# A change to a kernel

A Trainium2 kernel in raw Bass. Each change is traced through the code before it is run; then its result is given, and at the end why.

## The inputs

From the reference program:

~~~python
D_MODEL = 1024
BATCH = 1
SEQ = 256
DEPTH = 1
HEAD_DIM = 64
N_Q_HEADS = 8
N_KV_HEADS = 2
Q_PER_KV = N_Q_HEADS // N_KV_HEADS
ATTN_WIDTH = N_Q_HEADS * HEAD_DIM
KV_WIDTH = N_KV_HEADS * HEAD_DIM
WINDOW = 128
ATTN_BLOCK = WINDOW
ROPE_THETA = 10000.0
CONV_WIDTH = D_MODEL - ATTN_WIDTH
CONV_K = 3
IN_PROJ_WIDTH = ATTN_WIDTH + 2 * KV_WIDTH + 3 * CONV_WIDTH
SPLITS = (ATTN_WIDTH, ATTN_WIDTH + KV_WIDTH, ATTN_WIDTH + 2 * KV_WIDTH,
          ATTN_WIDTH + 2 * KV_WIDTH + CONV_WIDTH, ATTN_WIDTH + 2 * KV_WIDTH + 2 * CONV_WIDTH)
PEER_HEADS = 8
PEER_KEYS = 128
PEER_EXPERTS = PEER_KEYS * PEER_KEYS
PEER_TOPK = 16
PEER_QDIM = 256
PEER_HALF = PEER_QDIM // 2
PEER_CHUNK = 128
N_MOD = 6
EPS = 1e-6
NEG = -1e30
N_META = 16
S5_WIDTH = D_MODEL // 2
S5_GROUP = 16
S5_GROUPS = S5_WIDTH // S5_GROUP
S5_STATE = 64
DT_MIN = 1e-3
DT_MAX = 1e-1
M_HEADS = 4
M_DK = D_MODEL // 8
M_DV = D_MODEL // 4
M_QK_WIDTH = M_HEADS * M_DK
M_V_WIDTH = M_HEADS * M_DV
M_CHUNK = 64
def setup_inputs(seed=0):
    out = dict(first_inputs(seed))
    for name, value in second_inputs(seed + 1).items():
        if name != "x":
            out[name + "_2"] = value
    return out
def setup_inputs(seed=0):
    import zlib
    import numpy as np
    out = dict(_drawn_inputs(seed))
    spreads = {}
    factors = {'norm1_g': 6.857,
     'q_norm_g': 8.0,
     'k_norm_g': 8.0,
     'sinks': 64.0,
     'attn_out_g': 8.0,
     'conv_out_g': 8.0,
     'norm2_g': 8.0,
     'peer_wq': 3.906,
     'peer_subkeys': 3.933,
     'peer_u': 4.337,
     'peer_v': 3.873,
     'qk_conv_b_2': 8.0,
     's5_lambda_re_2': 64.0,
     's5_lambda_im_2': 58.248,
     's5_log_dt_2': 60.952,
     's5_b_re_2': 64.0,
     's5_b_im_2': 64.0,
     's5_c_re_2': 64.0,
     's5_c_im_2': 64.0,
     'm_norm_g_2': 7.803,
     'ln1_b_2': 2.681,
     'b_up_2': 4.607,
     'ln2_b_2': 2.759}
    for name, (base, spread) in spreads.items():
        noise = np.random.default_rng([zlib.crc32(name.encode()), seed]).standard_normal(out[name].shape)
        drawn = base * np.exp(spread * noise) if base else spread * noise
        out[name] = __import__('jax').numpy.asarray(drawn.astype(out[name].dtype))
    for name, factor in factors.items():
        out[name] = (out[name] * factor).astype(out[name].dtype)
    return out
~~~

## The kernel

This version passes the check below. Parts that the changes do not touch are left out, as marked.

~~~python
from contextlib import ExitStack
import math
import numpy as np
import concourse.bass as bass
from concourse import mybir
ALU = mybir.AluOpType
ACT = mybir.ActivationFunctionType
F32 = mybir.dt.float32
U32 = mybir.dt.uint32
I32 = mybir.dt.int32
X = mybir.AxisListType.X
P = 128
D = 1024
KD = D // P
SEQ = 256
TT = SEQ // P
# ... lines 17 to 23 left out
CW = D - AW
# ... lines 25 to 34 left out
FF = 4 * D
ALPHA = 2.0 ** 0.25
LOWEST = -3.0e38
TWO_PI = 2.0 * math.pi
C1 = 6.28125
C2 = float(np.float32(np.round((TWO_PI - C1) * 2.0 ** 22) / 2.0 ** 22))
C3 = TWO_PI - C1 - C2
PI_IN = 3.1415925
RING = 3
# ... lines 44 to 49 stand in the diff
ROUTE = 2 * TOPK
EXPERTS = HEADS * TOPK
H2_BANK = (6, 0)
SUM_BANK = 2
TURN_H2 = 8
WQB_AT = {9: 0, 11: 1, 13: 2, 15: 3, 30: 4, 32: 5, 34: 6, 36: 7}
WQ_AT = {17: 8, 20: 9, 23: 10, 26: 11, 40: 12, 43: 13, 46: 14, 49: 15}
SCORE_AT = {28: [(2, 0), (2, 1)], 38: [(0, 1), (1, 1)], 51: [(3, 0), (3, 1)]}
ADA_AT = {54: 10, 58: 11}
# ... lines 59 to 66 left out
def plan():
    chunks, groups, lasts = [], [], []
    def add(name, w, c, n, k0=0, kt=KD, gs=(), last=None):
# ... lines 70 to 99 left out
    by_tile = [(nm + str(t), m) for t in range(TT) for nm in ("u", "q2", "k2") for m in range(4)]
    for nm, c in (("u", U0), ("q2", Q0), ("k2", K0)):
        add("in2", "w_in_2", c, 512, gs=by_tile if nm == "k2" else [])
# ... lines 103 to 107 left out
    for n in range(2):
        add("glu", "s5_w_glu_2", D * n, D, kt=4, gs=[("glu", 4 * n + i) for i in range(4)])
# ... lines 110 to 113 left out
    for n in range(8):
        add("up", "w_up_2", 512 * n, 512, gs=[("up", 4 * n + m) for m in range(4)])
    for n in range(8):
        add("down", "w_down_2", 0, D, k0=4 * n, kt=4, gs=[])
    return chunks, groups, lasts
CHUNKS, GROUPS, LASTS = plan()
LAST_USE = {i: last for i, last in enumerate(LASTS) if last}
FRONT = 1 + max(i for i, last in enumerate(LASTS) if last == ("out1", 1))
SLOT = [c % (RING + 1) if c < FRONT else (c - 1) % RING for c in range(len(CHUNKS))]
TURN = [SLOT[:c].count(SLOT[c]) for c in range(len(CHUNKS))]
BEFORE = [max((b for b in range(c) if SLOT[b] == SLOT[c]), default=None) for c in range(len(CHUNKS))]
LAST_ADA = max(i for i, c in enumerate(CHUNKS) if c[0] == "ada")
for _i, _nm in enumerate(("u1", "q21", "k21")):
# ... lines 127 to 132 left out
GROUP_BANK, GROUP_USE = {}, {}
# ... lines 134 to 143 left out
def build(nc, T, out):
    with ExitStack() as ctx:
        def sb(name, shape, dt=F32):
            return ctx.enter_context(nc.sbuf_tensor(name, shape, dt))
        def sem(name):
            return ctx.enter_context(nc.semaphore(name))
# ... lines 150 to 155 left out
        xres = sb("xres", [P, TT, D])
        featT = sb("featT", [P, KD, LEN])
        hbuf = sb("hbuf", [P, TT, D])
        modr = sb("modr", [P, 6 * D])
        wk = sb("work", [P, 8704])
        G = sb("gathered", [P, GW * D])
        vec = sb("vectors", [P, 4 * D])
# ... lines 163 to 176 left out
        bn = sb("bn", [P, TT, 2, 6])
# ... lines 178 to 189 left out
        psum = ctx.enter_context(nc.psum_tensor("psum", [P, 8, 512], F32))
# ... lines 191 to 193 left out
        hp = G[:, 0:1032].rearrange("p (m n) -> p m n", m=CT)
        qkv = G[:, 1032:2568].rearrange("p (t n) -> p t n", t=TT)
        qkr = G[:, 2568:3848].rearrange("p (t n) -> p t n", t=TT)
        S = G[:, 3848:4872].rearrange("p (j k) -> p j k", j=QPK)
        pT = G[:, 4872:5896].rearrange("p (b j q) -> p b j q", b=2, j=QPK)
        qT = G[:, 5896:6920].rearrange("p (t j q) -> p t j q", t=TT, j=QPK)
        attn = G[:, 6920:7944].rearrange("p (t n) -> p t n", t=TT)
        slots = [ring[:, _s, :] for _s in range(RING)] + [G[:, 8192:12288]]
# ... lines 202 to 207 left out
        ada_part = vec[:, 2816:3840].rearrange("p (s n) -> p s n", s=2)
        rp = wk[:, 2304:3584].rearrange("p (n a b) -> p n a b", n=2, b=HD // 2)
        A1, A2, attn_g = vec[:, 0:D], vec[:, D:2 * D], vec[:, 2 * D:2 * D + AW]
        qg, kg = vec[:, 2560:2624], vec[:, 2624:2688]
        sinks = vec[:, 2688:2696]
        shift1, scale1, gate1, shift2, scale2, gate2 = (modr[:, D * i:D * (i + 1)] for i in range(6))
# ... lines 214 to 228 left out
        rows = G[:, :].rearrange("p (s n) -> p s n", s=NU + NV)
        u_rows, v_rows = rows[:, 0:NU, :], rows[:, NU:NU + NV, :]
        h2_rows = [psum[:, b:b + 2, :].rearrange("p b n -> p (b n)") for b in H2_BANK]
        diag = modr[:, 0:D].rearrange("p (s n) -> p s n", s=8)
        peer_out = modr[:, D:2 * D]
        ln0_g, ln0_b = vec[:, 0:D], vec[:, D:2 * D]
# ... lines 235 to 247 left out
        turn_a = modr[:, 4248:4792].rearrange("p (s i n) -> p s i n", s=2, i=SI)
        bdT = modr[:, 0:1024].rearrange("p (s q n) -> p s q n", s=2, q=4)
        cd = modr[:, 1024:2048].rearrange("p (s i n) -> p s i n", s=2, i=SI)
        qk_in = modr[:, 2048:4248].rearrange("p (m n) -> p m n", m=8)
        gyT = uT[:, :, META:LEN]
        row_a = modr[0:MH, 4792:5608].rearrange("p (s n) -> p s n", s=3)
        meta_part = modr[:, 5632:6144]
        vtok = G[:, 0:3 * MH * (DV + 1)].rearrange("p (t h n) -> p t h n", t=3, h=MH)
        vals_of = vtok[:, :, :, 0:DV]
        otok = G[:, 3084:5132].rearrange("p (t n) -> p t n", t=TT)
        gs = G[:, 5132:7180].rearrange("p (t n) -> p t n", t=TT)
        gm = G[:, 7180:9228].rearrange("p (t n) -> p t n", t=TT)
        qkT = G[:, 9228:11404].rearrange("p (m n) -> p m n", m=8)
        row_b = G[0:MH, 11404:12220].rearrange("p (s n) -> p s n", s=3)
        num_banks = [psum[:, b:b + 2, 0:DV + 1] for b in (6, 4)]
        QW = 4 * LEN
        s5t = [wk[:, QW * i:QW * (i + 1)].rearrange("p (i n) -> p i n", i=4) for i in range(8)]
        PT = wk[:, 0:3072].rearrange("p (b h n) -> p b h n", b=3, h=MH)
        hm = wk[:, 3072:5120].rearrange("p (t n) -> p t n", t=TT)
        tmp2 = wk[:, 5120:7168].rearrange("p (t n) -> p t n", t=TT)
        ffT = wk[:, 0:8192].rearrange("p (k n) -> p k n", k=FF // P)
# ... lines 269 to 274 stand in the diff
        turned = sem("turned")
        turn_read = sem("turn_read")
        u_full = [sem(f"u_full{i}") for i in range(NU)]
        v_full = [sem(f"v_full{i}") for i in range(NV)]
        S_ = {}
        def flag(name):
            if name not in S_:
                S_[name] = sem(name)
            return S_[name]
# ... lines 284 to 286 left out
        def bank_of(name, i):
            return psum[:, GROUP_BANK[(name, i)], :]
# ... lines 289 to 322 left out
        turn_no = {u: n for n, u in enumerate(turns)}
        def turn_bank(*u):
            return psum[:, 4 + turn_no[u] % 2, :]
# ... lines 326 to 329 left out
        def read_wait(eng, name, i):
            g = (name, i)
            eng.wait_ge(bank_free[GROUP_BANK[g]], GROUP_USE[g] + 1)
# ... lines 333 to 341 left out
        def _(sp):
            for c, (_, w, k0, kt, col, n) in enumerate(CHUNKS):
# ... lines 344 to 350 left out
                elif b is not None:
                    sp.wait_ge(flag("down_used"), b - (len(CHUNKS) - 8) + 1)
                dst = slots[SLOT[c]][:, 0:kt * n].rearrange("p (k n) -> p k n", k=kt)
                src = T[w].rearrange("(k p) n -> p k n", p=P)[:, k0:k0 + kt, col:col + n]
                sp.dma_start(dst, src).then_inc(ring_full[SLOT[c]], 16)
                if c == LAST_ADA + 3:
                    turn_read_wait(sp, "sc", TT - 1, 3)
                    group_wait(sp, "ada", 11)
                    for dst, name in ((ln0_g, "ln0_g_2"), (ln0_b, "ln0_b_2")):
                        sp.dma_start(dst, rowvec(name, 0, D)).then_inc(flag("in_ln0"), 16)
                    sp.dma_start(xmeta, T["meta_tokens_2"]).then_inc(flag("in_ln0"), 16)
                    sp.dma_start(bc_raw, T["s5_bc"]).then_inc(flag("in_bc"), 16)
                if c == LAST_ADA + 4:
                    sp.wait_ge(flag("h0_ready"), TT)
                    for i, lo in ((0, V0), (1, O0), (2, GS0), (3, GM0)):
                        sp.dma_start(vec[:, D * i:D * (i + 1)], rowvec("b_in_2", lo, lo + D)).then_inc(
# ... lines 367 to 372 left out
        def _(pool):
# ... lines 374 to 433 left out
            for t in range(3):
                for n in range(2):
                    read_wait(pool, "v2", 3 * n + t)
            pool.wait_ge(flag("in_bias2"), 64)
            v_bias = vec[:, 0:D].rearrange("p (h n) -> p h n", h=MH)
# ... lines 439 to 441 left out
            for i, (nm, dst) in enumerate((("o2", otok), ("gs", gs), ("gm", gm))):
                for j in range(2 * TT):
                    read_wait(pool, nm, j)
                pool.tensor_tensor(dst, dst, over(vec[:, D * (i + 1):D * (i + 2)], 1, TT),
                                   ALU.add).then_inc(flag("gate_biased"), 1)
            pool.drain()
            pool.dma_start(m_norm, rowvec("m_norm_g_2", 0, D)).then_inc(flag("in_ln1"), 16)
            pool.dma_start(ln1_g, rowvec("ln1_g_2", 0, D)).then_inc(flag("in_ln1"), 16)
            pool.dma_start(ln1_b, rowvec("ln1_b_2", 0, D)).then_inc(flag("in_ln1"), 16)
            pool.wait_ge(flag("glu_read"), 1)
            pool.dma_start(ln2_g, rowvec("ln2_g_2", 0, D)).then_inc(flag("in_ln2"), 16)
            pool.dma_start(ln2_b, rowvec("ln2_b_2", 0, D)).then_inc(flag("in_ln2"), 16)
        @block.tensor
        def _(pe):
# ... lines 456 to 460 left out
            def transpose_tile(name, t, src, rows_=P, ready=None):
                for q in range(2):
                    bank = begin_turn(name, t, q)
# ... lines 464 to 470 left out
            def next_chunk():
                c = used[0]
                used[0] += 1
                pe.wait_ge(ring_full[SLOT[c]], 16 * (TURN[c] + 1))
                kt, n = CHUNKS[c][3], CHUNKS[c][5]
                return slots[SLOT[c]][:, 0:kt * n].rearrange("p (k n) -> p k n", k=kt)
            def group(name, i, lhs, rhs, kt, m, n, mid=None):
                bank, use = GROUP_BANK[(name, i)], GROUP_USE[(name, i)]
                if use:
                    pe.wait_ge(bank_free[bank], use)
# ... lines 481 to 485 left out
                last.then_inc(bank_full[bank], 1)
# ... lines 487 to 492 left out
            def ada(i, w=None):
                w = next_chunk() if w is None else w
                bank = begin_turn("ada", i, 0)
# ... lines 496 to 551 left out
            def first_chunk(name, ready, nm):
# ... lines 553 to 555 left out
                for t in range(TT):
                    lo, hi = t * P, (t + 1) * P
                    for m in range(4):
                        bank, use = GROUP_BANK[(nm, m)], GROUP_USE[(nm, m)]
                        if t == 0:
                            pe.wait_ge(bank_free[bank], use)
# ... lines 562 to 566 left out
                        if t:
                            last.then_inc(bank_full[bank], 1)
                    if t == 0:
                        turn_read_wait(pe, name, 1, 1)
            def turn_h1(t):
                for q in range(2):
                    bank = begin_turn("h1", t, q)
# ... lines 574 to 580 left out
            def turn_rotated(t):
                pe.wait_ge(flag("rope_done"), t + 1)
                bank = begin_turn("qT", t, 0)
# ... lines 584 to 587 left out
                bank = begin_turn("kT", t, 0)
                pe.transpose(bank[:, 0:P], qkr[:, t, AW:QKW], ident[:, :]).then_inc(turned, 1)
# ... lines 590 to 600 left out
            def unit_turn(unit):
                t, s = unit // NKV, unit % NKV
                pe.wait_ge(flag("exp_done"), unit + 1)
                for b in range(t + 1):
                    bank = begin_turn("P", t, 2 * s + b)
# ... lines 606 to 652 left out
            bank = begin_turn("css", 0, 0)
# ... lines 654 to 661 left out
            def turn_attention(t):
                bank = begin_turn("m", t, 0)
# ... lines 664 to 668 left out
            def score_step(b, t):
                bank = begin_turn("sc", t, b)
# ... lines 671 to 694 left out
            for a in range(4):
                read_wait(pe, "wqa", a)
# ... lines 697 to 705 left out
            for a in range(4, 8):
                read_wait(pe, "wqa", a)
# ... lines 708 to 724 left out
            for e in range(EXPERTS):
# ... lines 726 to 737 left out
                for b, t in SCORE_AT.get(e, ()):
                    for a in range(4 * b, 4 * b + 4):
                        read_wait(pe, "wqb" if b < 2 else "wq", a)
# ... lines 741 to 746 left out
            for e in range(EXPERTS):
# ... lines 748 to 752 left out
                if e == 44:
                    in2_chunks["u"] = next_chunk()
# ... lines 755 to 757 left out
                if e == 60:
                    in2_chunks["q2"] = next_chunk()
# ... lines 760 to 763 left out
            for c in range(2):
                bank = begin_turn("bd", c, 0)
                for q in range(4):
                    last = pe.transpose(bank[:, q * P:(q + 1) * P], bd[:, c, q * P:(q + 1) * P],
                                        ident[:, :])
                last.then_inc(turned, 1)
            tile_columns("k2", 0)
            transpose_tile("h0", 1, hbuf[:, 1, :], ready=(flag("h0_ready"), 2))
            turn_read_wait(pe, "h0", 1, 1)
            def s5_in(q, i):
                if i == 0:
                    read_wait(pe, "u1", q)
# ... lines 776 to 782 left out
                for j in range(2):
                    lo = 32 * (2 * (i // 2) + j)
                    pe.matmul(psum[:, 6 + j, 0:LEN], bdT[lo:lo + 32, c, q, :], uT[lo:lo + 32, q, :],
                              start=True, stop=True).then_inc(flag("bu_full"), 1)
            def s5_out(q):
# ... lines 788 to 790 left out
                for i in range(4):
                    for c in range(2):
                        last = pe.matmul(psum[32 * i:32 * i + 32, 6, 0:SEQ], cd[:, c, 4 * q + i, :],
# ... lines 794 to 801 left out
            for m in range(4):
                by_feature("k21", m, in2_chunks["k2"], m, lo1, hi1)
# ... lines 804 to 811 left out
            def meta_parts(n, w):
                bank = begin_turn("vm", n, 0)
                for c in range(2):
                    for j in range(4):
                        last = pe.matmul(bank[32 * j:32 * j + 32, :], featT[:, 2 * j + c, 0:32],
# ... lines 817 to 821 left out
            w = next_chunk()
# ... lines 823 to 829 left out
            w = next_chunk()
# ... lines 831 to 834 left out
            w = next_chunk()
# ... lines 836 to 840 left out
            w = next_chunk()
            by_token("o2", 2, 0, w, featT, base=META)
            by_token("o2", 3, 1, w, featT, base=META)
            w = next_chunk()
# ... lines 845 to 849 left out
            w = next_chunk()
            by_token("gs", 2, 0, w, featT, base=META)
            by_token("gs", 3, 1, w, featT, base=META)
            w = next_chunk()
# ... lines 854 to 856 left out
            bank = begin_turn("ga", 0, 0)
            pe.transpose(bank[0:META, 0:MH], row_b[:, 0, 0:META], ident[0:MH, 0:MH])
            for t in range(TT):
                lo = META + t * P
                pe.transpose(bank[:, MH * (1 + t):MH * (2 + t)], row_b[:, 0, lo:lo + P],
                             ident[0:MH, 0:MH])
                last = pe.transpose(bank[:, MH * (3 + t):MH * (4 + t)], row_b[:, 2, lo:lo + P],
# ... lines 864 to 866 left out
            w = next_chunk()
            by_token("gm", 2, 0, w, featT, base=META)
            pe.wait_ge(flag("y_read"), 4)
            for h in range(MH):
                last = pe.matmul(psum[:, 6 + h // 2, (h % 2) * SEQ:(h % 2 + 1) * SEQ],
# ... lines 872 to 879 left out
            w = next_chunk()
# ... lines 881 to 883 left out
            for b in range(3):
                nr = META if b == 0 else P
                lo = 0 if b == 0 else META + (b - 1) * P
                for hh in range(2):
# ... lines 888 to 892 left out
                    for h in (2 * hh, 2 * hh + 1):
                        last = pe.matmul(psum[0:nr, 6 + n % 2, (h % 2) * SEQ + first:(h % 2 + 1) * SEQ],
# ... lines 895 to 919 left out
            w = next_chunk()
            glu(1, 0, w)
            heads_pair(2)
            heads_pair(3)
            glu(1, 1, w)
            tile_by_tile("hm", hm, "hm_ready", two_chunks("mo"))
            tile_by_tile("mix", gs, "mix_ready", two_chunks("wo"))
            first_chunk("hb", "hb_ready", "up")
            for n in range(1, 8):
# ... lines 929 to 948 stand in the diff
                act.dma_start(dst, src).then_inc(flag(name), 16)
            load(pack[:, :], T["pack"], "in_pack")
            load(xres[:, :, :], T["x"].rearrange("(t p) n -> p t n", p=P), "in_x")
            load(modr[0:1, 0:2 * D], T["ada_b"][0:2 * D].partition_broadcast(1), "in_mod")
            load(pos_i[:, :], T["positions"], "in_pos")
            load(A1[0:1, :], T["norm1_g"][0:D].partition_broadcast(1), "in_mod")
            load(qg, rowvec("q_norm_g", 0, HD), "in_vec")
            load(kg, rowvec("k_norm_g", 0, HD), "in_vec")
            load(sinks, rowvec("sinks", 0, NQ), "in_vec")
# ... lines 958 to 966 left out
            def read_turn(dst, src, *u, func=None, **kw):
                turn_wait(act, *u)
                ins = act.activation(dst, src, func, **kw) if func else act.copy(dst, src)
                ins.then_inc(turn_read, 1)
            def read_ada(i):
                at = ADA_ORDER.index(i)
# ... lines 973 to 977 left out
            for t in range(TT):
                row_root(xres[:, t, :], t, junk_a, D, "n1_sd")
# ... lines 980 to 988 left out
            def read_group(dst, name, i, n=512, m=P, func=None, **kw):
                group_wait(act, name, i)
                src = bank_of(name, i)[0:m, 0:n]
                ins = act.activation(dst, src, func, **kw) if func else act.copy(dst, src)
# ... lines 993 to 998 left out
            def head_roots(t):
                act.wait_ge(flag("qk_ss"), t + 1)
                at = slice(10 * t, 10 * t + 10)
# ... lines 1002 to 1010 left out
            load(modr[:, 2 * D:], rowvec("ada_b", 2 * D, 6 * D), "in_mod2")
            load(A2, rowvec("norm2_g", 0, D), "in_vec2")
# ... lines 1013 to 1055 left out
            def keep_rows(t):
                act.wait_ge(flag("h2_ready"), t + 1)
                act.copy(h2_rows[t], hbuf[:, t, :]).then_inc(flag("h2_kept"), 1)
# ... lines 1059 to 1068 left out
            row_root(xres[:, 0, :], 0, junk_n2, D, "n2_sd")
# ... lines 1070 to 1084 left out
            row_root(xres[:, 1, :], 1, junk_n2, D, "n2_sd")
# ... lines 1086 to 1109 left out
            def read_columns(nm, t, m):
# ... lines 1111 to 1115 left out
                at = 4 * ("u", "q2", "k2").index(nm) + m
# ... lines 1117 to 1119 left out
            for e in range(EXPERTS):
# ... lines 1121 to 1125 left out
                if e - 1 in WQ_AT:
# ... lines 1127 to 1129 left out
                    read_out(act.copy(qpT[:, :, a, :], src), "wq", a)
# ... lines 1131 to 1172 left out
            for m in range(4):
                read_columns("k2", 0, m)
            to_features("h0", 1, META + P)
            def s5_read(q, i):
                if q and i == 0:
                    act.wait_ge(flag("bu_taken"), q)
                for j in range(2):
                    act.wait_ge(flag("bu_full"), 8 * q + 2 * i + j + 1)
                    act.copy(s5t[6 + i % 2][:, 2 * (i // 2) + j, :],
                             psum[:, 6 + j, 0:LEN]).then_inc(flag("bu_read"), 1)
# ... lines 1183 to 1187 left out
            for m in range(4):
                read_columns("k2", 1, m)
# ... lines 1190 to 1197 left out
            def read_value(i):
# ... lines 1199 to 1202 left out
                read_out(act.copy(vals_of[0:m, t, 2 * n:2 * n + 2, :], src), "v2", i)
# ... lines 1204 to 1250 left out
            act.copy(gcol[0:META, 0:MH], turn_bank("ga", 0, 0)[0:META, 0:MH])
            act.copy(gcol[:, MH:5 * MH], turn_bank("ga", 0, 0)[:, MH:5 * MH]).then_inc(turn_read, 1)
# ... lines 1253 to 1265 left out
            for i, dst in enumerate((otok, gs, gm)):
                act.wait_ge(flag("gate_biased"), i + 1)
                act.activation(dst, dst, ACT.Sigmoid).then_inc(flag("gate_sig"), 1)
            def read_glu(z):
                for n in range(2):
                    for t in range(TT):
                        dst = (xres, tmp2)[z][:, t, 512 * n:512 * (n + 1)]
# ... lines 1273 to 1277 left out
                               bias=ln_eps_c).then_inc(flag("hv_sd"), 1)
            read_glu(1)
            act.drain().then_inc(flag("glu_read"), 1)
            for t in range(TT):
                to_features("hm", t, t * P)
            for t in range(TT):
                to_features("mix", t, t * P)
            for t in range(TT):
                ln_root(t, "l1")
# ... lines 1287 to 1292 stand in the diff
        def _(dve):
            def tt(o, a, b, op):
                return dve.tensor_tensor(o, a, b, op)
            def ts(o, a, s1, s2=None, op0=ALU.mult, op1=None):
                if op1 is None:
                    return dve.tensor_scalar(o, a, s1, None, op0)
                return dve.tensor_scalar(o, a, s1, s2, op0, op1)
            def stt(o, a, s, b, op0=ALU.mult, op1=ALU.add):
                return dve.scalar_tensor_tensor(out=o, in0=a, scalar=s, in1=b, op0=op0, op1=op1)
            def reduced_rest(dst, k_f, quarter=0):
                stt(dst, k_f, -C2, dst)
                dve.drain()
                stt(dst, k_f, -C3, dst)
                dve.drain()
                ts(dst, dst, 0.5 * math.pi * quarter, PI_IN, ALU.add, ALU.min)
                dve.drain()
                return ts(dst, dst, -PI_IN, None, ALU.max)
            def reduce_angle(dst, ang, k_i, k_f, quarter=0):
                ts(k_i, ang, 1.0 / TWO_PI, 0.25 * quarter, ALU.mult, ALU.add)
# ... lines 1312 to 1314 left out
                stt(dst, k_f, -C1, ang)
                dve.drain()
                return reduced_rest(dst, k_f, quarter)
# ... lines 1318 to 1332 left out
            reduce_angle(rope_t[:, 0, :, :], rope_t[:, 2, :, :], k_i, rope_t[:, 3, :, :],
                         quarter=1).then_inc(flag("rope_reduced"), 1)
            def add_mod(i):
# ... lines 1336 to 1338 left out
                sl = modr[:, 512 * i:512 * (i + 1)]
                read_out(tt(sl, sl, bank_of("ada", i), ALU.add), "ada", i)
# ... lines 1341 to 1343 left out
            dve.tensor_copy(A1, psum[:, 6:8, :].rearrange("p b n -> p (b n)"))
            dve.drain()
            for half in range(2):
                sl = slice(512 * half, 512 * (half + 1))
                group_wait(dve, "ada", 2 + half)
                read_out(stt(A1[:, sl], bank_of("ada", 2 + half), 1.0, A1[:, sl], ALU.add, ALU.mult),
                         "ada", 2 + half)
                dve.drain()
                for t in range(TT):
                    stt(hbuf[:, t, sl], xres[:, t, sl], rs[:, t:t + 1], A1[:, sl], ALU.mult, ALU.mult)
            for half in range(2):
                sl = slice(512 * half, 512 * (half + 1))
                group_wait(dve, "ada", half)
                dve.drain()
                tt(hbuf[:, 0, sl], hbuf[:, 0, sl], bank_of("ada", half), ALU.add).then_inc(
                    flag("h1_ready"), 1)
                read_out(tt(hbuf[:, 1, sl], hbuf[:, 1, sl], bank_of("ada", half), ALU.add), "ada", half)
                dve.drain().then_inc(flag("h1_ready"), 1)
            def modulated(t, gain, shift, name):
                stt(hbuf[:, t, :], xres[:, t, :], rs[:, t:t + 1], gain, ALU.mult, ALU.mult)
                dve.drain()
                tt(hbuf[:, t, :], hbuf[:, t, :], shift, ALU.add).then_inc(flag(name), 1)
            dve.wait_ge(flag("in_vec"), 16 * 3)
            dve.wait_ge(flag("rope_tab"), 1)
            for t in range(TT):
                read_wait(dve, "q1", t)
                read_wait(dve, "kv1", t)
                at = slice(10 * t, 10 * t + 10)
# ... lines 1372 to 1394 left out
                for lo, at, op in ((0, 0, ALU.subtract), (32, 10, ALU.add)):
# ... lines 1396 to 1401 left out
            def gate_convolution(m):
                read_wait(dve, "cc", m)
                group_wait(dve, "cu", m)
                sl = hp[:, m, 2:2 + SEQ]
                read_out(tt(sl, sl, bank_of("cu", m)[:, 0:SEQ], ALU.mult), "cu", m)
            def convolve():
# ... lines 1408 to 1410 left out
                for k in (1, 2):
                    dve.drain()
                    for m in range(CT):
                        stt(cy[:, m, :], hp[:, m, k:k + SEQ], w[:, k, m:m + 1], cy[:, m, :])
# ... lines 1415 to 1422 left out
            def merge_convolution(t):
                if t == 0:
                    turn_read_wait(dve, "css", 0, 0)
                cols = slice(t * P, (t + 1) * P)
                dve.reciprocal(css[:, cols], css[:, cols])
                dve.drain()
                for m in range(CT):
                    last = stt(featT[:, CT + m, cols], cy[:, m, cols], pk("conv_g")[:, m:m + 1],
                               css[:, cols], ALU.mult, ALU.mult)
                last.then_inc(flag("conv_merged"), 1)
            def attention_norm(t):
# ... lines 1434 to 1436 left out
                stt(attn[:, t, :], attn[:, t, :], rs[:, t:t + 1], attn_g, ALU.mult,
                    ALU.mult).then_inc(flag("attn_normed"), 1)
            def unit_softmax(unit):
# ... lines 1440 to 1443 left out
                sp4 = psum[:, 6:8, :].rearrange("p b (j k) -> p (b j) k", j=2)[:, :, 0:nk]
                Sv = S[:, :, 0:nk]
                stt(Sv, sp4, HD ** -0.5, over(mk, 1, QPK))
# ... lines 1447 to 1451 left out
                tt(esink, sinks[:, 4 * s:4 * s + 4], rmax, ALU.subtract)
                tt(Sv, Sv, over(rmax, 2, nk), ALU.subtract).then_inc(flag("S_shifted"), 1)
# ... lines 1454 to 1461 left out
            def unit_out(unit):
# ... lines 1463 to 1465 left out
                tt(attn[:, t, 256 * s:256 * s + 256].rearrange("p (j d) -> p j d", j=QPK),
                   psum[:, 6, 0:256].rearrange("p (j d) -> p j d", j=QPK),
# ... lines 1468 to 1496 left out
            def residual(t, n):
                i = TT * n + t
                group_wait(dve, "out1", i)
                part = junk_x[:, n, :]
                read_out(tt(part, bank_of("out1", i), gate1[:, 512 * n:512 * (n + 1)], ALU.mult),
                         "out1", i)
                dve.drain()
                sl = xres[:, t, 512 * n:512 * (n + 1)]
                return tt(sl, sl, part, ALU.add)
# ... lines 1506 to 1508 left out
            residual(0, 1).then_inc(flag("x1_ready"), 1)
# ... lines 1510 to 1514 left out
            tt(hbuf[:, 0, :], hbuf[:, 0, :], shift2, ALU.add).then_inc(flag("h2_ready"), 1)
            attention_norm(1)
            def route_piece(n, i):
# ... lines 1518 to 1560 left out
                elif i == 11:
                    tt(top[:, hs, :], top[:, hs, :], over(rsm[:, h0:h1], 2, TOPK),
                       ALU.subtract).then_inc(flag("top_shifted"), 1)
# ... lines 1564 to 1611 left out
            def variance(src, t, name, rows_=P, at=None):
# ... lines 1613 to 1617 left out
                dve.bn_aggr(mv[0:rows_, at, :], bn[0:rows_, t, :, :]).then_inc(flag(name + "_var"), 1)
# ... lines 1619 to 1626 left out
            def read_sum(t):
                summed_wait(dve, t)
                for half in range(2):
                    sl = slice(512 * half, 512 * (half + 1))
# ... lines 1631 to 1638 left out
            def first_tile_input(i):
# ... lines 1640 to 1645 left out
                elif i == 2:
                    for half in range(2):
                        dve.bn_stats(bn[:, 0, half, :], xres[:, 0, 512 * half:512 * (half + 1)])
                    dve.bn_aggr(mv[0:META, TT, :], bn[0:META, 1, :, :]).then_inc(flag("me_var"), 1)
                elif i == 3:
                    dve.bn_aggr(mv[:, 0, :], bn[:, 0, :, :]).then_inc(flag("l0_var"), 1)
# ... lines 1652 to 1660 left out
                elif i == 7:
                    stt(xmeta, xmeta, rs[0:META, 1:2], ln0_b[0:META, :]).then_inc(flag("meta_ready"), 1)
                elif i == 8:
                    stt(hbuf[:, 0, :], hbuf[:, 0, :], rs[:, 0:1], ln0_b).then_inc(flag("h0_ready"), 1)
# ... lines 1665 to 1787 left out
            for e in range(EXPERTS):
                dot_expert(e)
                if e == 0:
                    residual(1, 1).then_inc(flag("x1_ready"), 1)
# ... lines 1792 to 1820 left out
            for g in range(2):
                r = slice(64 * g, 64 * g + 64)
# ... lines 1823 to 1832 left out
            def s5_quad(q):
# ... lines 1834 to 1842 left out
                tt(zi, a, b, ALU.subtract)
# ... lines 1844 to 1852 left out
                tt(a, a, b, ALU.subtract)
# ... lines 1854 to 1858 left out
            def s5_y(q):
                dve.wait_ge(flag("y_full"), q + 1)
                stt(gyT[:, q, :], gyT[:, q, :], pk("s5_d")[:, q:q + 1],
                    psum[:, 6, 0:SEQ]).then_inc(flag("y_read"), 1)
# ... lines 1863 to 1872 left out
            stt(f, f, 0.0, l1p, ALU.min, ALU.subtract)
# ... lines 1874 to 1876 left out
            tt(ra, li, rN, ALU.subtract)
# ... lines 1878 to 1888 left out
            for m in range(4):
                read_wait(dve, "q21", m)
                read_wait(dve, "k21", m)
# ... lines 1892 to 1895 left out
            for k in range(1, 4):
                dve.drain()
                for m in range(8):
                    stt(qkT[:, m, :], qk_in[:, m, k:k + LEN], w[:, k, m:m + 1], qkT[:, m, :])
# ... lines 1900 to 1902 left out
            for b in range(3):
                nr, lo = (META, 0) if b == 0 else (P, (b - 1) * P)
                for h in range(MH):
                    src = psum[0:nr, 6 + h // 2, (h % 2) * SEQ + lo:(h % 2 + 1) * SEQ]
# ... lines 1907 to 1915 left out
            for b in (1, 2):
                sl = PT[:, b, :, (b - 1) * P:b * P]
                tt(sl, sl, over(causal[:, :], 1, MH), ALU.mult)
            dve.drain()
            n = 0
            for b in range(3):
                nr, lo = (META, 0) if b == 0 else (P, (b - 1) * P)
                for hh in range(2):
                    dve.wait_ge(flag("st_full"), n + 1)
                    src = psum[0:nr, 6 + n % 2, :].rearrange("p (h n) -> p h n", h=2)[:, :, lo:SEQ]
                    dst = PT[0:nr, b, 2 * hh:2 * hh + 2, lo:SEQ]
                    stt(dst, src, DK ** -0.5, dst, ALU.mult, ALU.mult).then_inc(flag("st_read"), 1)
# ... lines 1928 to 1934 left out
            for t in range(TT):
                for hh in range(2):
                    at = slice(MH * t + 2 * hh, MH * t + 2 * hh + 2)
# ... lines 1938 to 1941 left out
                    stt(dens[:, at], dens[:, at], -1.0, dens[:, at], ALU.mult, ALU.max)
# ... lines 1943 to 1950 left out
                    for h in (2 * hh, 2 * hh + 1):
                        dve.bn_stats(hbn[:, MH * t + h, :], h4[:, t, h, :])
# ... lines 1953 to 1957 left out
            for t in range(TT):
# ... lines 1959 to 1961 left out
                for h in range(MH):
                    i = MH * t + h
                    ts(h4[:, t, h, :], h4[:, t, h, :], hmv[:, i, 0:1], hrs[:, i:i + 1], ALU.subtract,
# ... lines 1965 to 1969 left out
            for t in range(TT):
                tt(gs[:, t, :], gs[:, t, :], xres[:, t, :], ALU.mult)
# ... lines 1972 to 1974 left out
            for t in range(TT):
                for n in range(2):
                    i = TT * n + t
                    sl = slice(512 * n, 512 * (n + 1))
                    group_wait(dve, "mo", i)
                    read_out(tt(gm[:, t, sl], gm[:, t, sl], bank_of("mo", i), ALU.mult), "mo", i)
                    dve.drain()
                    tt(gs[:, t, sl], gs[:, t, sl], gm[:, t, sl], ALU.add)
                dve.drain().then_inc(flag("mix_ready"), 1)
            def residual(src, t, half):
                sl = slice(512 * half, 512 * (half + 1))
                last = stt(xres[:, t, sl], hbuf[:, t, sl], ALPHA, src)
                dve.drain()
                dve.bn_stats(bn[:, t, half, :], xres[:, t, sl])
                return last
            for t in range(TT):
                for n in range(2):
                    i = TT * n + t
                    group_wait(dve, "wo", i)
# ... lines 1994 to 2010 stand in the diff
    import concourse.bacc as _bacc
    from concourse.bass_utils import run_bass_kernel_spmd as _run
    A = {n: np.ascontiguousarray(a) for n, a in inputs.items()}
    def cols(v, n):
        return v.reshape(n, P).T
    def state(a):
        return np.moveaxis(a.reshape((SI, P) + a.shape[2:]), 0, 1)
    b_in, w_in2 = A["b_in_2"].reshape(-1), A["w_in_2"][0]
# ... lines 2019 to 2031 left out
    host = {
        "pack": np.concatenate([given[n] for n, _ in PACK], axis=1),
        "positions": A["positions"].reshape(TT, P).T,
        "x": A["x"].reshape(SEQ, D),
# ... lines 2036 to 2056 left out
    out = nc.dram_tensor("out_0_dram", (SEQ, D), F32, kind="ExternalOutput").ap()
    build(nc, T, out)
    r = _run(nc, [arrays], core_ids=[0])
    return r.results[0]["out_0_dram"].reshape(1, SEQ, D)
~~~

## The check

Each version is built for the chip and then run in the instruction-level simulator with its race detector on. The run must end, and the outputs must be finite and agree with the reference within bounds. A version can fail by a data race, a semaphore race, a deadlock, NaN or inf, wrong values, a read of memory that it has not written, or a refusal by the build. The simulator fills memory that was never written with NaN and refuses most reads of bytes that still belong to an earlier tile.

## Change 1, to the kernel above

~~~diff
--- before.py
+++ after.py
@@ -44,6 +44,9 @@
 CHUNK = 4096
 GW = 12
 STEPS = 8
+WINOGRAD = 7
+PRODUCT_BANK = {1: 4, 2: 5, 3: 6, 5: 7, 7: 0, 6: 1, 4: 2}
+LAST_PRODUCTS = (1, 6, 2, 5, 3, 7, 4)
 NU = 5
 NV = 7
 ACC = 4
@@ -269,6 +272,10 @@
         m_norm, ln1_g, ln1_b = vec[:, 0:D], vec[:, D:2 * D], vec[:, 2 * D:3 * D]
         ln2_g, ln2_b = modr[:, 0:D], modr[:, D:2 * D]
         fin = G[:, 0:2048].rearrange("p (t n) -> p t n", t=TT)
+        ff_sum = G[:, 2048:10240].rearrange("p (c s g n) -> p c s g n", c=8, s=4, g=2)
+        first_kept, common = G[:, 10240:10752], G[:, 10752:11264]
+        down_sum = [part.rearrange("p (s g n) -> p s g n", s=4, g=2) for part in
+                    (vec[:, 0:4 * D], modr[:, 2 * D:6 * D])]
         ring_full = [sem(f"ring_full{i}") for i in range(RING + 1)]
         bank_full = [sem(f"bank_full{i}") for i in range(8)]
         bank_free = [sem(f"bank_free{i}") for i in range(8)]
@@ -929,20 +936,53 @@
                 w = next_chunk()
                 for m in range(4):
                     by_feature("up", 4 * n + m, w, m, 0, SEQ)
-            for n in range(8):
-                w = next_chunk()
+            def down_products(n, w):
+                def weights(kk, half, g):
+                    return w[:, 2 * g + kk, 512 * half:512 * (half + 1)]
+                def tokens(t, kk, g):
+                    return ffT[:, 4 * n + 2 * g + kk, t * P:(t + 1) * P]
+                def tokens_sum(i, g):
+                    return ff_sum[:, n, i - 1, g, :]
+                def weights_sum(i, g):
+                    return down_sum[n % 2][:, i - 1, g, :]
+                sides = {1: (lambda g: tokens(0, 0, g), lambda g: weights(0, 0, g)),
+                         2: (lambda g: tokens(0, 1, g), lambda g: weights(1, 0, g)),
+                         3: (lambda g: tokens_sum(4, g), lambda g: weights(1, 1, g)),
+                         4: (lambda g: tokens(1, 1, g), lambda g: weights_sum(4, g)),
+                         5: (lambda g: tokens_sum(1, g), lambda g: weights_sum(1, g)),
+                         6: (lambda g: tokens_sum(2, g), lambda g: weights_sum(2, g)),
+                         7: (lambda g: tokens_sum(3, g), lambda g: weights_sum(3, g))}
+                order = (1, 2, 3, 5, 7, 6, 4) if n < WINOGRAD - 1 else LAST_PRODUCTS
                 pe.wait_ge(flag("ff_ready"), n + 1)
-                for t in range(TT):
-                    for half in range(2):
-                        for k in range(4):
-                            last = pe.matmul(psum[:, 4 + 2 * t + half, :],
-                                             ffT[:, 4 * n + k, t * P:(t + 1) * P],
-                                             w[:, k, 512 * half:512 * (half + 1)],
-                                             start=(n == 0 and k == 0), stop=(n == 7 and k == 3))
-                        if n == 7:
-                            last.then_inc(flag("down_done"), 1)
-                if n < 7:
+                pe.wait_ge(flag("ff_summed"), n + 1)
+                for j, i in enumerate(order):
+                    if j == (3 if n < WINOGRAD - 1 else 1):
+                        pe.wait_ge(flag("down_summed"), n + 1)
+                    if n == 0 and i == 7:
+                        for m in range(4):
+                            read_wait(pe, "up", 28 + m)
+                    a, b = sides[i]
+                    for g in range(2):
+                        last = pe.matmul(psum[:, PRODUCT_BANK[i], :], a(g), b(g),
+                                         start=(n == 0 and g == 0), stop=(n == WINOGRAD - 1 and g == 1))
+                    if n == WINOGRAD - 1:
+                        last.then_inc(flag("product_full"), 1)
+                if n < WINOGRAD - 1:
                     last.then_inc(flag("down_used"), 1)
+            for n in range(WINOGRAD):
+                down_products(n, next_chunk())
+            w = next_chunk()
+            pe.wait_ge(flag("ff_ready"), 8)
+            for i, bank in enumerate((3, PRODUCT_BANK[1], PRODUCT_BANK[6], PRODUCT_BANK[2])):
+                t, half = i // 2, i % 2
+                if i:
+                    pe.wait_ge(flag("product_read"), i)
+                if i == 1:
+                    pe.wait_ge(flag("first_kept"), 1)
+                for k in range(4):
+                    last = pe.matmul(psum[:, bank, :], ffT[:, 28 + k, t * P:(t + 1) * P],
+                                     w[:, k, 512 * half:512 * (half + 1)], start=(k == 0), stop=(k == 3))
+                last.then_inc(flag("down_done"), 1)
         @block.scalar
         def _(act):
             def load(dst, src, name):
@@ -1287,6 +1327,8 @@
                 to_features("hb", t, t * P)
             for k in range(FF // P):
                 read_group(ffT[:, k, :], "up", k, n=SEQ, func=ACT.Relu, bias=pk("b_up")[:, k:k + 1])
+            act.wait_ge(flag("product_full"), 1)
+            act.copy(first_kept, psum[:, PRODUCT_BANK[1], :]).then_inc(flag("first_kept"), 1)
             for t in range(TT):
                 ln_root(t, "l2")
         @block.vector
@@ -1994,17 +2036,80 @@
                     read_out(residual(bank_of("wo", i), t, n), "wo", i)
                 variance(None, t, "l1")
                 normalise(hbuf[:, t, :], xres[:, t, :], t, ln1_g, ln1_b, "l1", "hb_ready")
-            for n in range(8):
+            def square(n):
                 read_wait(dve, "up", 4 * n + 3)
                 for m in range(3):
                     read_wait(dve, "up", 4 * n + m)
                 sl = ffT[:, 4 * n:4 * n + 4, :]
                 tt(sl, sl, sl, ALU.mult).then_inc(flag("ff_ready"), 1)
+            def sum_tokens(n):
+                k2 = ffT[:, 4 * n:4 * n + 4, :].rearrange("p (g a) (t n) -> p g a t n", a=2, t=TT)
+                a11, a12, a21, a22 = (k2[:, :, a, t, :] for t in range(TT) for a in range(2))
+                s1, s2, s3, s4 = (ff_sum[:, n, i, :, :] for i in range(4))
+                dve.drain()
+                tt(s1, a21, a22, ALU.add)
+                tt(s3, a11, a21, ALU.subtract)
+                dve.drain()
+                tt(s2, s1, a11, ALU.subtract)
+                dve.drain()
+                tt(s4, a12, s2, ALU.subtract).then_inc(flag("ff_summed"), 1)
+            def sum_weights(n):
+                c = len(CHUNKS) - 8 + n
+                dve.wait_ge(ring_full[SLOT[c]], 16 * (TURN[c] + 1))
+                if n >= 2:
+                    dve.wait_ge(flag("down_used"), n - 1)
+                w4 = slots[SLOT[c]].rearrange("p (g a h n) -> p g a h n", g=2, a=2, h=2)
+                b11, b12, b21, b22 = (w4[:, :, a, h, :] for a in range(2) for h in range(2))
+                t1, t2, t3, t4 = (down_sum[n % 2][:, i, :, :] for i in range(4))
+                tt(t1, b12, b11, ALU.subtract)
+                tt(t3, b22, b12, ALU.subtract)
+                dve.drain()
+                tt(t2, b22, t1, ALU.subtract)
+                dve.drain()
+                tt(t4, t2, b21, ALU.subtract).then_inc(flag("down_summed"), 1)
+            for n in range(7):
+                square(n)
+                sum_tokens(n)
+            dve.drain()
+            sum_weights(0)
+            square(7)
+            for n in range(1, WINOGRAD):
+                sum_weights(n)
+            def product(i):
+                dve.wait_ge(flag("product_full"), LAST_PRODUCTS.index(i) + 1)
+                return psum[:, PRODUCT_BANK[i], :]
+            def quarter(t, half):
+                return xres[:, t, 512 * half:512 * (half + 1)], hbuf[:, t, 512 * half:512 * (half + 1)]
+            (r00, h00), (r01, h01), (r10, h10), (r11, h11) = (
+                quarter(t, half) for t in range(TT) for half in range(2))
+            stt(r00, h00, ALPHA, product(1)).then_inc(flag("product_read"), 1)
+            dve.wait_ge(flag("first_kept"), 1)
+            tt(common, first_kept, product(6), ALU.add).then_inc(flag("product_read"), 1)
+            tt(r00, r00, product(2), ALU.add).then_inc(flag("product_read"), 1)
+            dve.drain()
+            stt(r01, h01, ALPHA, common)
+            stt(r11, h11, ALPHA, product(5))
+            dve.drain()
+            tt(r01, r01, product(5), ALU.add)
+            dve.drain()
+            tt(r01, r01, product(3), ALU.add)
+            tt(common, common, product(7), ALU.add)
+            dve.drain()
+            stt(r10, h10, ALPHA, common)
+            tt(r11, r11, common, ALU.add)
+            dve.drain()
+            tt(r10, r10, product(4), ALU.subtract)
             dve.wait_ge(flag("in_ln2"), 32)
             for t in range(TT):
                 for half in range(2):
-                    dve.wait_ge(flag("down_done"), 2 * t + half + 1)
-                    residual(psum[:, 4 + 2 * t + half, :], t, half)
+                    sl = slice(512 * half, 512 * (half + 1))
+                    i = 2 * t + half
+                    bank = (3, PRODUCT_BANK[1], PRODUCT_BANK[6], PRODUCT_BANK[2])[i]
+                    dve.wait_ge(flag("down_done"), i + 1)
+                    dve.drain()
+                    tt(xres[:, t, sl], xres[:, t, sl], psum[:, bank, :], ALU.add)
+                    dve.drain()
+                    dve.bn_stats(bn[:, t, half, :], xres[:, t, sl])
                 variance(None, t, "l2")
                 normalise(fin[:, t, :], xres[:, t, :], t, ln2_g, ln2_b, "l2", "fin_ready")
 def kernel(**inputs):
~~~

### Trace

1. The hunks in order.
 - Constants: `WINOGRAD = 7`, `PRODUCT_BANK` (products 1,2,3,5,7,6,4 in banks 4,5,6,7,0,1,2) and `LAST_PRODUCTS`.
 - Buffers: `ff_sum` = G 2048:10240, `first_kept` = G 10240:10752, `common` = G 10752:11264, and `down_sum` over vec 0:4096 and modr 2048:6144.
 - PE: seven chunks as seven products each, then chunk 7 as four plain groups. New semaphores are `ff_summed`, `down_summed`, `product_full`, `product_read` and `first_kept`; `down_done` is kept.
 - ACT: copies bank 4 into `first_kept`.
 - DVE: `square`, `sum_tokens`, `sum_weights`, the combination, then the last addition with `bn_stats`.

2. Shapes. `ff_sum` is 8·4·2·128 = 8192 columns, which is 10240−2048. Each `down_sum` part is 4·2·512 = 4096 columns. G has 12·1024 = 12288, so 11264 fits. A down chunk has kt=4 and n=1024, so `w4` splits 4096 as (g 2, a 2, h 2, n 512) and k = 2g+a, which agrees with `w[:, 2 * g + kk, ...]`.

3. Algebra. `a11..a22` run t outer and a inner, so a12 is token tile 0 with odd k. `b12` is a=0, half 1. S1=a21+a22, S2=S1−a11, S3=a11−a21, S4=a12−S2; T1=b12−b11, T2=b22−T1, T3=b22−b12, T4=T2−b21. The products are a11b11, a12b21, S4b22, a22T4, S1T1, S2T2 and S3T3, as `sides` has them. Outputs: r00=P1+P2; r01=P1+P6+P5+P3; r11=P1+P6+P7+P5; r10=P1+P6+P7−P4. These are Winograd's identities, and ALPHA·h enters each quarter once. Chunk 7 adds t=i//2, half=i%2 in both engines. The values are right if the ordering holds.

4. Could the ring be overwritten under DVE's new reads? Down n≥3 refills after `down_used` ≥ n−2. PE's increment for n−3 follows its wait for `down_summed` n−2, and the T4 operation that raises it comes after drains covering T1 to T3. For n=7 SP needs 5, and six increments occur. DVE waits on `ring_full[SLOT[c]]` at the full multiple of 16, and the slot's next load cannot start before that use. Sound.

5. Reuse of `down_sum[n % 2]`: `sum_weights(2)` waits for `down_used` ≥ 1, given by PE's last matmul of n=0. Matmuls complete in program order, so its T reads are finished. n=6 waits for 5, from n=4. The line `dve.wait_ge(flag("down_used"), n - 1)` closes this.

6. Old contents. vec held ln1 data, read by DVE before the drain ahead of `sum_weights(0)`. ln2 stays in modr 0:2048, below the new part. gs and gm in G are last read by PE for "mix" and by DVE, and DVE has waited on "wo" groups since. Some older users of modr are in left-out lines; those printed precede the "wo" waits.

7. Deadlock? PE n=0 needs `ff_ready` 1 and `ff_summed` 1, both from the first DVE trip. DVE's `square(0..6)` needs up groups that PE issues before any down work. At i=7 PE waits for up reads 28..31 by ACT, which need nothing from DVE. DVE's `square(7)` gives `ff_ready` 8. The largest `ff_summed` and `down_summed` waits are 7, and seven increments exist. No cycle appears.

8. PSUM groups. Each product has its own bank, with start only at n=0, g=0 and stop at n=6, g=1. No other start clears these bits meanwhile. The `GROUP_BANK` lines are left out. The printed read waits before i=7 suggest banks 0 to 3 for up, and the four groups 28..31 would then release bank 3 too. Final groups reuse 4, 1 and 5 after `product_read` 1, 2, 3, and bank 4 also after `first_kept`.

9. Who reads bank 4 after product 1? ACT: `act.wait_ge(flag("product_full"), 1)` then `act.copy(first_kept, psum[:, PRODUCT_BANK[1], :])`. DVE: `stt(r00, h00, ALPHA, product(1))`, whose wait is also `product_full` ≥ 1. DVE waits for `first_kept` only after that stt, and ACT never waits for `product_read`. Both 512-column reads can start on the same increment. The Trainium skill's PSUM page says ScalarE and VectorE reads of one bank × quadrant at the same time collide, reads against reads included, and return wrong data. Nothing orders the pair, and DVE is likely idle by then, so overlap is probable. Whether the detector flags two reads is not certain from the printed text.

10. The combination on DVE, one operation at a time. stt writes r00; tt writes `common`; `tt(r00, r00, product(2), ALU.add)` reads r00. No drain stands between the first and the third. Do the waits between supply an order? `first_kept` comes from ACT, which does not depend on the stt. `product_full` 2 and 3 come from PE, which waits for `product_read` only in the later chunk 7 loop. So no semaphore path leads from the stt's completion to the third operation.

11. Does the intervening tt suffice? The Trainium skill's VectorE page says DRAIN is not a visibility fence and that a same-engine read after write wants a semaphore, though it measured one intervening operation as removing the stale read. That is a timing observation, not an ordering edge. The code around treats distance as insufficient: r01 and r11 are written by two stts, and a drain precedes `tt(r01, r01, product(5), ALU.add)`; the convolution drains between passes of several operations. A detector that needs an edge would report r00.

12. Remaining combination: `common` is drained before r01 reads it, r11 is drained before its addition, `tt(common, common, product(7))` is drained before r10 and r11, and r10 is drained before P4. The last loop drains on both sides of each addition. `square` is drained before `sum_tokens`. Each operation takes at most one PSUM input.

13. Weighing. Arithmetic, counts, ring reuse and capacity hold. Two unordered pairs remain: r00 written then read on DVE without a drain, present on every schedule, and the ACT and DVE reads of bank 4 released by one increment. Both are in the same class, and bank 4 comes first in time. The expectation is a data race report, with some chance that the detector accepts the distance and ignores read pairs.

Verdict before the run: it fails with a data race (chance of passing: 34 in 100).

### Result

The version failed with a data race.

~~~text
PsumBankConflict: PSUM bank conflict (core 0): Activation READ(psum) and the earlier DVE READ(psum) both use PSUM bank 4, partitions 0-31, and nothing orders them: the earlier instruction is DVE instruction #1482 and engine Activation is only synchronized with DVE instructions through #1477.
Prior Instruction I-10075 : DVE TensorScalarPtr wait:S[product_full]>=1 out=[dt.float32@xres_set:[[2048, 128], [1, 512]]] in=[dt.float32@hbuf_set:[[2048, 128], [1, 512]], 1.189207115002721, dt.float32@psum_set+2048:[[4096, 128], [1, 512]]] op0=AluOpType.mult reverse0=False op1=AluOpType.add reverse1=False apply_transpose=False is_tensor_scalar_addr=False is_scalar_tensor_tensor=True is_tensor_tensor_scan=False negate_second_output=False  update:S[product_read]++1
Current Instruction I-7826 : ACT TensorCopy wait:S[product_full]>=1 out=[dt.float32@gathered_set+10240:[[12288, 128], [1, 512]]] in=[dt.float32@psum_set+2048:[[4096, 128], [1, 512]]]  update:S[first_kept]++1
~~~

## Trying a fix

Step 9 found this fault: DVE #1482 is `stt(r00, h00, ALPHA, product(1))`, and Activation, synchronized only through #1477, copies bank 4. Making ACT wait for `product_read` orders them without a cycle. Step 11's undrained r00 is mended too.

~~~diff
--- before.py
+++ after.py
@@ -1329,4 +1329,5 @@
                 read_group(ffT[:, k, :], "up", k, n=SEQ, func=ACT.Relu, bias=pk("b_up")[:, k:k + 1])
             act.wait_ge(flag("product_full"), 1)
+            act.wait_ge(flag("product_read"), 1)
             act.copy(first_kept, psum[:, PRODUCT_BANK[1], :]).then_inc(flag("first_kept"), 1)
             for t in range(TT):
@@ -2086,4 +2087,5 @@
             dve.wait_ge(flag("first_kept"), 1)
             tt(common, first_kept, product(6), ALU.add).then_inc(flag("product_read"), 1)
+            dve.drain()
             tt(r00, r00, product(2), ALU.add).then_inc(flag("product_read"), 1)
             dve.drain()
~~~

The stt raises `product_read` to 1 before waiting for `first_kept`, so ACT's new wait is satisfiable. The second increment follows ACT's copy, and counts stay unchanged. The drain separates r00's write from its read. No buffer grows. The remaining risk is a hidden fault in the last loop or in left-out bank assignments; the printed waits there appear sufficient, so a pass is likely. Chance of passing: 84 in 100.

The patched version passed the check.

The run confirms that the pair on bank 4 is ordered; the patched version was not run on a chip. The wait cures the fault: whichever engine is late, ACT's copy starts after the `stt` has completed. It gives up the overlap of those two reads, which the bank could not allow, and keeps all seven products. The drain before the second addition to `r00` was not tested alone. Beside the new wait that pair does not need it: the `stt` raises `product_read`, ACT's copy waits for that and raises `first_kept`, and DVE waits for `first_kept` before it reads `r00` again.

## Why change 1 failed

The deciding rule, stated by the PSUM page of the Trainium skill and enforced by the check, is that two engines must not access one bank × quadrant at once, reads against reads included. A shared wait on the producer gives no order between its readers. Before the change the printed lines had DVE alone read the down results, so no second reader needed ordering. By that page a chip would be harmed too when the reads overlap: `PSUM_COLLISION` and mostly wrong data in the readers. That overlap is not run here.

The trace in hindsight. The forecast was right. Step 9 decided it, and its doubt whether the detector flags two reads is settled by the message, which does.

Steps 10 and 11 name a second hazard, the write and later read of r00 on DVE with no drain between. The message does not report it, and the patched version adds the drain together with the new wait, so the runs leave open whether the check would have refused it.

Step 8 rested on the left-out `GROUP_BANK` lines and step 6 partly on unseen users of modr. The pass shows no fault from either.

To carry over. When a change lets a second engine access the same PSUM bank × quadrant, even only to read it, check for a semaphore path that orders the two accesses: waiting on the same producer increment does not.
